# Attention bias moved from TensorE to VectorE, with expert weight slots, load order and fixed expert count rearranged

A Trainium2 kernel in raw Bass, reviewed for correctness before it was run.

## The reference

~~~python
import math
import jax, jax.numpy as jnp
from jax import lax
import numpy as np
D_MODEL = 2048
BATCH = 1
SEQ = 256
DEPTH = 2
CHUNK = 64
D_MIX = D_MODEL
N_MIXERS = 4
GROUP_W = D_MIX // N_MIXERS
LRU_HEADS = 4
LRU_BLOCK = GROUP_W // LRU_HEADS
LRU_CONV = 4
LRU_C = 8.0
SCONV_W = 3
GLA_HEADS = 4
GLA_DK = GROUP_W // (2 * GLA_HEADS)
GLA_DV = GROUP_W // GLA_HEADS
GLA_RANK = 16
GLA_TAU = 16.0
ATT_HEADS = 4
ATT_HD = GROUP_W // ATT_HEADS
ATT_PREV_CHUNKS = 8
ATT_BAND = ATT_PREV_CHUNKS + 1
REL_CLIP = 256
N_GROUPS = 4
EXPERTS_PER_GROUP = 4
N_EXPERTS = N_GROUPS * EXPERTS_PER_GROUP
TOP_K = 2
D_EXPERT = D_MODEL // 4
LN_EPS = 1e-5
RMS_EPS = 1e-6
DN_ALPHA = (2 * DEPTH) ** 0.25
DN_BETA = (8 * DEPTH) ** -0.25
IN_SPLITS = (GROUP_W, GROUP_W,
             GROUP_W, GROUP_W, GROUP_W,
             GLA_HEADS * GLA_DK, GLA_HEADS * GLA_DK, GROUP_W, GROUP_W, GLA_RANK,
             GROUP_W, GROUP_W, GROUP_W)
D_IN = sum(IN_SPLITS)
SPLIT_POINTS = tuple(int(p) for p in np.cumsum(IN_SPLITS)[:-1])
kernel_name = 'hybrid_parallel_mixers_hier_moe_deepnorm'
def layer_norm(x, g, b):
    xf = x.astype(jnp.float32)
    mu = jnp.mean(xf, -1, keepdims=True)
    var = jnp.mean(jnp.square(xf - mu), -1, keepdims=True)
    return ((xf - mu) * lax.rsqrt(var + LN_EPS)).astype(x.dtype) * g + b
def causal_dwconv(x, w):
    k, c = w.shape
    return lax.conv_general_dilated(x, w[:, None, :].astype(x.dtype), window_strides=(1,),
                                    padding=[(k - 1, 0)],
                                    dimension_numbers=('NWC', 'WIO', 'NWC'),
                                    feature_group_count=c)
def rg_lru(u, w_a, b_a, w_x, b_x, lam):
    bn, s, _ = u.shape
    ub = u.reshape(bn, s, LRU_HEADS, LRU_BLOCK)
    r = jax.nn.sigmoid(jnp.einsum('bshi,hij->bshj', ub, w_a).reshape(bn, s, GROUP_W) + b_a)
    i = jax.nn.sigmoid(jnp.einsum('bshi,hij->bshj', ub, w_x).reshape(bn, s, GROUP_W) + b_x)
    log_a = (-LRU_C * r.astype(jnp.float32)) * jax.nn.softplus(-lam.astype(jnp.float32))
    a = jnp.exp(log_a)
    mult = jnp.sqrt(-jnp.expm1(2.0 * log_a))
    bterm = mult * (i * u).astype(jnp.float32)
    def combine(c1, c2):
        a1, b1 = c1
        a2, b2 = c2
        return a1 * a2, a2 * b1 + b2
    _, h = lax.associative_scan(combine, (a, bterm), axis=1)
    return h.astype(u.dtype)
def gla(q, k, v, g, a_lr, w_a2, b_a2, norm_w):
    f32 = jnp.float32
    bn, s, _ = q.shape
    nc = s // CHUNK
    q = q.reshape(bn, nc, CHUNK, GLA_HEADS, GLA_DK).astype(f32) * (GLA_DK ** -0.5)
    k = k.reshape(bn, nc, CHUNK, GLA_HEADS, GLA_DK).astype(f32)
    v = v.reshape(bn, nc, CHUNK, GLA_HEADS, GLA_DV).astype(f32)
    log_alpha = jax.nn.log_sigmoid((a_lr @ w_a2 + b_a2).astype(f32)) / GLA_TAU
    log_alpha = log_alpha.reshape(bn, nc, CHUNK, GLA_HEADS, GLA_DK)
    bcum = jnp.cumsum(log_alpha, axis=2)
    b_last = bcum[:, :, -1]
    q_dec = q * jnp.exp(bcum)
    k_inv = k * jnp.exp(-bcum)
    k_end = k * jnp.exp(b_last[:, :, None] - bcum)
    scores = jnp.einsum('bnthk,bnshk->bnhts', q_dec, k_inv)
    causal = jnp.tril(jnp.ones((CHUNK, CHUNK), dtype=bool))
    scores = jnp.where(causal, scores, 0.0)
    o_intra = jnp.einsum('bnhts,bnshv->bnthv', scores, v)
    chunk_kv = jnp.einsum('bnshk,bnshv->nbhkv', k_end, v)
    decay = jnp.exp(b_last).transpose(1, 0, 2, 3)
    def step(state, inp):
        d, kv = inp
        return state * d[..., None] + kv, state
    s0 = jnp.zeros((bn, GLA_HEADS, GLA_DK, GLA_DV), f32)
    _, prev = lax.scan(step, s0, (decay, chunk_kv))
    o_inter = jnp.einsum('bnthk,nbhkv->bnthv', q_dec, prev)
    o = o_intra + o_inter
    o = o * lax.rsqrt(jnp.mean(o * o, -1, keepdims=True) + RMS_EPS)
    o = o.reshape(bn, s, GROUP_W).astype(g.dtype) * norm_w
    return o * jax.nn.silu(g)
def chunk_local_attention(q, k, v, rel_bias):
    f32 = jnp.float32
    bn, s, _ = q.shape
    nc = s // CHUNK
    q = q.reshape(bn, nc, CHUNK, ATT_HEADS, ATT_HD)
    k = k.reshape(bn, nc, CHUNK, ATT_HEADS, ATT_HD)
    v = v.reshape(bn, nc, CHUNK, ATT_HEADS, ATT_HD)
    pad = ((0, 0), (ATT_PREV_CHUNKS, 0), (0, 0), (0, 0), (0, 0))
    kp = jnp.pad(k, pad)
    vp = jnp.pad(v, pad)
    band_idx = jnp.arange(nc)[:, None] + jnp.arange(ATT_BAND)[None, :]
    kb = kp[:, band_idx].reshape(bn, nc, ATT_BAND * CHUNK, ATT_HEADS, ATT_HD)
    vb = vp[:, band_idx].reshape(bn, nc, ATT_BAND * CHUNK, ATT_HEADS, ATT_HD)
    scores = jnp.einsum('bnqhd,bnkhd->bnhqk', q, kb).astype(f32) * (ATT_HD ** -0.5)
    qpos = jnp.arange(CHUNK)
    kpos = jnp.arange(ATT_BAND * CHUNK) - ATT_PREV_CHUNKS * CHUNK
    rel_idx = jnp.clip(qpos[:, None] - kpos[None, :], -REL_CLIP, REL_CLIP) + REL_CLIP
    bias = rel_bias[:, rel_idx].astype(f32)
    valid = (jnp.arange(nc)[:, None] - ATT_PREV_CHUNKS + jnp.arange(ATT_BAND)[None, :]) >= 0
    valid = jnp.repeat(valid, CHUNK, axis=1)
    scores = jnp.where(valid[None, :, None, None, :], scores + bias, -jnp.inf)
    p = jax.nn.softmax(scores, axis=-1).astype(v.dtype)
    o = jnp.einsum('bnhqk,bnkhd->bnqhd', p, vb)
    return o.reshape(bn, s, GROUP_W)
def hier_moe(x, w_rg, b_rg, w_re, b_re, w_gate, w_up, w_down):
    f32 = jnp.float32
    bn, s, d = x.shape
    xt = x.reshape(-1, d)
    g_prob = jax.nn.softmax((xt @ w_rg).astype(f32) + b_rg.astype(f32), axis=-1)
    g_val, g_idx = lax.top_k(g_prob, 1)
    e_logits = ((xt @ w_re).astype(f32) + b_re.astype(f32)).reshape(-1, N_GROUPS, EXPERTS_PER_GROUP)
    g_onehot = jax.nn.one_hot(g_idx[:, 0], N_GROUPS, dtype=f32)
    e_in_group = jnp.einsum('tg,tge->te', g_onehot, e_logits)
    e_val, e_loc = lax.top_k(e_in_group, TOP_K)
    e_w = jax.nn.softmax(e_val, axis=-1) * g_val
    e_idx = g_idx * EXPERTS_PER_GROUP + e_loc
    combine = jnp.sum(jax.nn.one_hot(e_idx, N_EXPERTS, dtype=f32) * e_w[..., None], axis=1)
    combine = combine.astype(x.dtype)
    out = jnp.zeros_like(xt)
    for e in range(N_EXPERTS):
        h = jax.nn.silu(xt @ w_gate[e]) * (xt @ w_up[e])
        out = out + combine[:, e:e + 1] * (h @ w_down[e])
    return out.reshape(bn, s, d)
def setup_inputs(seed: int = 0) -> dict:
    key = jax.random.key(seed)
    ks = jax.random.split(key, 32)
    f32 = jnp.float32
    L = DEPTH
    def nrm(k, shape, scale):
        return jax.random.normal(k, shape, f32) * scale
    a_c = jax.random.uniform(ks[9], (L, GROUP_W), f32, 0.9, 0.999)
    a_base = a_c ** (1.0 / LRU_C)
    lru_lam = jnp.log(a_base) - jnp.log1p(-a_base)
    return {
        'x': nrm(ks[0], (BATCH, SEQ, D_MODEL), 1.0),
        'ln0_g': 1.0 + nrm(ks[1], (D_MODEL,), 0.02),
        'ln0_b': nrm(ks[2], (D_MODEL,), 0.02),
        'w_in': nrm(ks[3], (L, D_MODEL, D_IN), D_MODEL ** -0.5),
        'conv_a_w': nrm(ks[4], (L, LRU_CONV, GROUP_W), LRU_CONV ** -0.5),
        'conv_a_b': nrm(ks[5], (L, GROUP_W), 0.02),
        'lru_wa': nrm(ks[6], (L, LRU_HEADS, LRU_BLOCK, LRU_BLOCK), LRU_BLOCK ** -0.5),
        'lru_ba': nrm(ks[7], (L, GROUP_W), 0.02),
        'lru_wx': nrm(ks[8], (L, LRU_HEADS, LRU_BLOCK, LRU_BLOCK), LRU_BLOCK ** -0.5),
        'lru_bx': nrm(ks[10], (L, GROUP_W), 0.02),
        'lru_lam': lru_lam,
        'conv_b_w': nrm(ks[11], (L, SCONV_W, GROUP_W), SCONV_W ** -0.5),
        'gla_wa2': nrm(ks[12], (L, GLA_RANK, GLA_HEADS * GLA_DK), GLA_RANK ** -0.5),
        'gla_ba2': nrm(ks[13], (L, GLA_HEADS * GLA_DK), 0.02),
        'gla_norm_w': 1.0 + nrm(ks[14], (L, GROUP_W), 0.02),
        'att_rel_bias': nrm(ks[15], (L, ATT_HEADS, 2 * REL_CLIP + 1), 0.1),
        'w_out': nrm(ks[16], (L, D_MIX, D_MODEL), DN_BETA * D_MIX ** -0.5),
        'ln1_g': 1.0 + nrm(ks[17], (L, D_MODEL), 0.02),
        'ln1_b': nrm(ks[18], (L, D_MODEL), 0.02),
        'w_rg': nrm(ks[19], (L, D_MODEL, N_GROUPS), D_MODEL ** -0.5),
        'b_rg': nrm(ks[20], (L, N_GROUPS), 0.01),
        'w_re': nrm(ks[21], (L, D_MODEL, N_EXPERTS), D_MODEL ** -0.5),
        'b_re': nrm(ks[22], (L, N_EXPERTS), 0.01),
        'w_gate': nrm(ks[23], (L, N_EXPERTS, D_MODEL, D_EXPERT), D_MODEL ** -0.5),
        'w_up': nrm(ks[24], (L, N_EXPERTS, D_MODEL, D_EXPERT), D_MODEL ** -0.5),
        'w_down': nrm(ks[25], (L, N_EXPERTS, D_EXPERT, D_MODEL), DN_BETA * D_EXPERT ** -0.5),
        'ln2_g': 1.0 + nrm(ks[26], (L, D_MODEL), 0.02),
        'ln2_b': nrm(ks[27], (L, D_MODEL), 0.02),
    }
def reference(x, ln0_g, ln0_b, w_in, conv_a_w, conv_a_b, lru_wa, lru_ba, lru_wx, lru_bx, lru_lam,
              conv_b_w, gla_wa2, gla_ba2, gla_norm_w, att_rel_bias, w_out, ln1_g, ln1_b,
              w_rg, b_rg, w_re, b_re, w_gate, w_up, w_down, ln2_g, ln2_b):
    h = layer_norm(x, ln0_g, ln0_b)
    for l in range(DEPTH):
        z = h @ w_in[l]
        (a_x, a_g, b_b, b_c, b_h, c_q, c_k, c_v, c_g, c_a, d_q, d_k, d_v) = jnp.split(z, SPLIT_POINTS, axis=-1)
        u = causal_dwconv(a_x, conv_a_w[l]) + conv_a_b[l]
        y_a = rg_lru(u, lru_wa[l], lru_ba[l], lru_wx[l], lru_bx[l], lru_lam[l]) * jax.nn.gelu(a_g)
        y_b = b_b * causal_dwconv(b_c * b_h, conv_b_w[l])
        y_c = gla(c_q, c_k, c_v, c_g, c_a, gla_wa2[l], gla_ba2[l], gla_norm_w[l])
        y_d = chunk_local_attention(d_q, d_k, d_v, att_rel_bias[l])
        mix = jnp.concatenate([y_a, y_b, y_c, y_d], axis=-1) @ w_out[l]
        h = layer_norm(DN_ALPHA * h + mix, ln1_g[l], ln1_b[l])
        ffn = hier_moe(h, w_rg[l], b_rg[l], w_re[l], b_re[l], w_gate[l], w_up[l], w_down[l])
        h = layer_norm(DN_ALPHA * h + ffn, ln2_g[l], ln2_b[l])
    return h
_drawn_inputs = setup_inputs
def setup_inputs(seed=0):
    import zlib
    import numpy as np
    out = dict(_drawn_inputs(seed))
    spreads = {}
    factors = {'conv_a_b': 3.297,
     'lru_ba': 64.0,
     'lru_bx': 59.693,
     'gla_wa2': 3.016,
     'gla_ba2': 8.0,
     'gla_norm_w': 8.0,
     'att_rel_bias': 8.0,
     'b_rg': 8.0,
     'b_re': 25.691}
    for name, (base, spread) in spreads.items():
        noise = np.random.default_rng([zlib.crc32(name.encode()), seed]).standard_normal(out[name].shape)
        drawn = base * np.exp(spread * noise) if base else spread * noise
        out[name] = __import__('jax').numpy.asarray(drawn.astype(out[name].dtype))
    for name, factor in factors.items():
        out[name] = (out[name] * factor).astype(out[name].dtype)
    return out
~~~

## The kernel before

This version passed the check below.

Parts that the change does not touch are left out, as marked.

~~~python
from contextlib import ExitStack
import itertools
import numpy as np
import concourse.bass as bass
from concourse import mybir
F32 = mybir.dt.float32
F32R = mybir.dt.float32r
I32 = mybir.dt.int32
U32 = mybir.dt.uint32
ALU = mybir.AluOpType
ACT = mybir.ActivationFunctionType
AX = mybir.AxisListType
P = 128
BLK = 32
KB = 256
BIG = 3.0e38
NEG = -1.0e30
W_IN = [("cqk", 2560), ("ax", 0), ("cv", 3072), ("dq", 4112), ("dk", 4624), ("cg", 3584), ("dv", 5136),
        ("ag", 512), ("bc", 1536), ("bh", 2048), ("bb", 1024)]
TOKEN_MAJOR = ("cv", "dv")
C_A = 4096
RANK = 16
MIX_K = (8, 0, 12, 4)
ROWS = {"conv_a_w": (0, 16), "conv_a_b": (16, 4), "lru_ba": (20, 4), "lru_bx": (24, 4), "lru_lam": (28, 4),
        "conv_b_w": (32, 12), "gla_ba2": (44, 2), "gla_norm_w": (46, 4)}
NROWS = 50
# ... lines 27 to 31 left out
def trunk(nc, x, ln0_g, ln0_b, w_in, conv_a_w, conv_a_b, lru_wa, lru_ba, lru_wx, lru_bx, lru_lam, conv_b_w,
          gla_wa2, gla_ba2, gla_norm_w, att_rel_bias, w_out, ln1_g, ln1_b, w_rg, b_rg, w_re, b_re,
          w_gate, w_up, w_down, ln2_g, ln2_b, out):
    _, T, D = x.shape
    L, E = w_gate.shape[0], w_gate.shape[1]
    F = w_gate.shape[3]
    KD = D // P
    KF = F // P
    NT = T // P
    CH = 64
    HEADS = 4
    G = w_rg.shape[2]
    NR = G + E
    NB_MAX = 2 * T // BLK + E
    N_IN = len(W_IN)
    N_OUT = D // 512
    NQ = 4 * (N_IN + N_OUT)
    UNITS = 6
    AHEAD = 3
    SLOTS = 10
    PER_E = 6
    FIXED = 2
    AHEAD_OF = {24: 0, 44: 1, 54: 2, 57: 3}
    assert NQ % UNITS == 0 and T == 256 and D == 2048 and F == 512
    ALPHA = float((2 * L) ** 0.25)
    LN_EPS, RMS_EPS = 1e-5, 1e-6
    LRU_C, TAU = 8.0, 16.0
    ctx = ExitStack()
    with ctx:
        def sb(name, shape, dt=F32):
            return ctx.enter_context(nc.sbuf_tensor(name, shape, dt))
        def semaphore(name):
            return ctx.enter_context(nc.semaphore(name))
        def signal(name, per_layer):
            return Signal(semaphore(name), per_layer)
        h = sb("h", [P, NT, D])
        room_at = (nc.sbuf_base + 31) // 32 * 32
        room = sb("room", [P, 184 * KB])
        spare = sb("spare", [P, 16 * KB])
        ring_at, arena_at = room_at, room_at + 96 * 1024
        SLOT_KIB = (None, 64, 80, 112, 0, 16, 128, 32, 48, 96)
        def part(name, shape, at):
            return nc.alloc_sbuf_tensor_at(name, shape, F32R, offset=at)
        def area(kib, words):
            return room[:, (96 + kib) * KB:(96 + kib) * KB + words]
        def unit(kib):
            return area(kib, 1024)
        def late(kib, words):
            return room[:, (64 + kib) * KB:(64 + kib) * KB + words]
        def blocks(ap, n):
            return ap.rearrange("p (b t) -> p b t", b=n)
        hT_hi = part("hT_hi", [P, KD, T], arena_at)
        hT_lo = part("hT_lo", [P, KD, T], arena_at + 16 * 1024)
        w_hi = [part(f"w_hi_{i}", [P, 4, 512], at) for i, at in enumerate(
            (arena_at + 32 * 1024, arena_at + 40 * 1024, ring_at + 48 * 1024, ring_at + 56 * 1024))]
        w_lo = [part(f"w_lo_{i}", [P, 4, 512], ring_at + 8 * 1024 * i) for i in range(UNITS)]
        hT = late(0, KD * T).rearrange("p (k t) -> p k t", k=KD)
        r_u, r_r, r_i, r_t = (late(4 * i, 1024) for i in range(4))
# ... lines 90 to 123 left out
        marked, weighed = (area(51, 4 * BLK)[:, i * NT * BLK:(i + 1) * NT * BLK].rearrange("p (t s) -> p t s", t=NT)
                           for i in range(2))
        slot_weight = area(51, 4 * BLK + 1)[:, 4 * BLK:4 * BLK + 1]
        wide = area(74, D)
        hmid, sgate, hmT = area(82, P), area(82, 2 * P)[:, P:2 * P], area(87, 2 * P)[:, P:2 * P]
        hot = area(87, NT * BLK).rearrange("p (t s) -> p t s", t=NT)
        block_iota = area(87, 3 * BLK)[:, 2 * BLK:3 * BLK]
        place_iota = area(87, 4 * BLK)[:, 3 * BLK:4 * BLK]
        par_rows = area(60, P)
        ident, ones, before, anti = sb("ident", [P, P]), sb("ones", [P, P]), sb("before", [P, P]), sb("anti", [P, P])
        causal = sb("causal", [P, P])
        par = sb("par", [P, L, NROWS])
        cs, csn = sb("cs", [P, L, 4]), sb("csn", [P, L, 4])
        sp = sb("sp", [P, 4, L * 4])
        lnc = sb("lnc", [P, 1 + 2 * L, 2, KD])
        fold = sb("fold", [P, 32])
        below = sb("below", [P, 4, 4])
        iota = sb("iota", [P, BLK])
        limits = sb("limits", [P, T // BLK - 1])
        slot_of = sb("slot_of", [P, 1])
        stats = sb("stats", [P, NT, 4, 6])
        mv = sb("mv", [P, NT, 2])
        rstd = sb("rstd", [P, NT, 2])
        sums, mean_neg, eps_col = sb("sums", [P, NT, 5]), sb("mean_neg", [P, NT]), sb("eps_col", [P, 1])
        nmax, rsum = sb("nmax", [P, 2, HEADS]), sb("rsum", [P, 2, HEADS])
        blast = sb("blast", [P, 8])
        br = sb("br", [P, NR])
# ... lines 151 to 166 left out
        M = small(294, (3, NT, 16))
# ... lines 168 to 179 left out
        ps = ctx.enter_context(nc.psum_tensor("ps", [P, 8, 512], F32))
# ... lines 181 to 191 left out
        w_loaded = [semaphore(f"w_loaded_{i}") for i in range(UNITS)]
        w_rounded, w_split, w_used = (signal(n, NQ) for n in ("w_rounded", "w_split", "w_used"))
        unit_loaded = [semaphore(f"unit_loaded_{s}") for s in range(SLOTS)]
        x_loaded = [[semaphore(f"x_loaded_{t}{i}") for i in range(2)] for t in range(NT)]
        par_loaded, lnc_loaded, lnc0_loaded = semaphore("par_loaded"), semaphore("lnc_loaded"), semaphore("lnc0_loaded")
        mask_ready = signal("mask_ready", 1)
        small_loaded, bias_loaded = signal("small_loaded", 16 * 5), signal("bias_loaded", 16)
        pads_ready = semaphore("pads_ready")
        router_loaded = signal("router_loaded", 16 * 4)
        lru_loaded = signal("lru_loaded", 16 * 2)
        gb_in_loaded = semaphore("gb_in_loaded")
        gb1_loaded = signal("gb1_loaded", 32)
        stored = semaphore("stored")
        consts = semaphore("consts")
        par_T, par_ready = semaphore("par_T"), semaphore("par_ready")
        sp_in, sp_exp, cs_ready = semaphore("sp_in"), semaphore("sp_exp"), semaphore("cs_ready")
        eps_ready = semaphore("eps_ready")
        sc_last, last_added, std_last = (
            signal("sc_last", 4 * NT), signal("last_added", 4 * NT), signal("std_last", NT))
        var_ready, std_ready = semaphore("var_ready"), semaphore("std_ready")
        xn_ready = [semaphore(f"xn_ready_{t}") for t in range(NT)]
        xnT_done, hT_act, hT_dve = (semaphore(n) for n in ("xnT_done", "hT_act", "hT_dve"))
        h_ready = semaphore("h_ready")
# ... lines 215 to 234 left out
        fold_ready = semaphore("fold_ready")
# ... lines 236 to 238 left out
        weighed_ready, place_done, y_rest = semaphore("weighed_ready"), semaphore("place_done"), semaphore("y_rest")
# ... lines 240 to 242 left out
        hot_ready, xrow_done, xrow_ready, xT_done, xe_ready, gu_done, sg_ready, hm_ready, hmT_done, hmT_ready = (
            semaphore(n) for n in ("hot_ready", "xrow_done", "xrow_ready", "xT_done", "xe_ready", "gu_done",
                                   "sg_ready", "hm_ready", "hmT_done", "hmT_ready"))
        y_done, y_ready, place_ready, sc_done, added = (
            semaphore(n) for n in ("y_done", "y_ready", "place_ready", "sc_done", "added"))
        gu_quarter, y_half = [semaphore(f"gu_quarter_{i}") for i in range(3)], semaphore("y_half")
# ... lines 249 to 265 left out
        def _(eng):
            def load_quarter(l, n):
                s, q = n // 4, n % 4
                if s < N_IN:
                    c0 = W_IN[s][1]
                    src = w_in[l, :, c0:c0 + 512].rearrange("(p k) n -> p k n", k=KD)[:, 4 * q:4 * q + 4, :]
                else:
                    c0, k0 = (s - N_IN) * 512, MIX_K[q]
                    src = w_out[l, :, c0:c0 + 512].rearrange("(k p) n -> p k n", p=P)[:, k0:k0 + 4, :]
                if n >= UNITS:
                    eng.wait_ge(w_used.sem, w_used.at(l, n - UNITS + 1))
                eng.dma_start(w_raw(n % UNITS), src).then_inc(w_loaded[n % UNITS], 16)
            def load_entry(l):
                if l:
                    last_block = expert_row(eng, 3, E - 1)
                    eng.wait_ge(y_half, last_block)
                for n in range(2):
                    load_quarter(l, n)
                if l:
                    eng.wait_ge(y_done, last_block)
                for n in range(2, UNITS):
                    load_quarter(l, n)
                if l == 0:
                    for v in range(2 * L):
                        for m in range(2):
                            src = ((ln1_g, ln1_b), (ln2_g, ln2_b))[v % 2][m][v // 2]
                            eng.dma_start(lnc[:, v + 1, m, :], src.rearrange("(p k) -> p k", k=KD)).then_inc(lnc_loaded, 16)
                    for m in range(1, L):
                        load_parameters(eng, m)
                eng.wait_ge(pads_ready, l + 1)
                for c in range(4):
# ... lines 297 to 306 left out
            def load_unit(l, u):
                e, i = u // PER_E, u % PER_E
                if u == SLOTS:
                    eng.wait_ge(rows_zero.sem, rows_zero.at(l, 1))
                    eng.dma_start(gain_1, ln1_g[l:l + 1].to_broadcast([P, D])).then_inc(gb1_loaded.sem, 16)
                    eng.dma_start(shift_rows[0:P:BLK, :], ln1_b[l].rearrange("(c n) -> c n", c=4)).then_inc(gb1_loaded.sem, 16)
                if e == FIXED and i == 0:
                    eng.wait_ge(tab_ready.sem, tab_ready.at(l, 1))
                if e >= FIXED and i == 0:
                    expert_regs["number"] = expert_row(eng, 2, e)
                if u >= SLOTS:
                    if u == SLOTS:
                        eng.wait_ge(tab_first.sem, tab_first.at(l, 1))
                    if u == SLOTS or (u - SLOTS) % PER_E == 0:
                        expert_regs["last_block"] = expert_row(eng, 3, (u - SLOTS) // PER_E)
                    eng.wait_ge((*gu_quarter, gu_done, y_half, y_done)[(u - SLOTS) % PER_E], expert_regs["last_block"])
                elif u == 1:
                    eng.wait_ge(lru_done.sem, lru_done.at(l, 1))
                elif u == 2:
                    eng.wait_ge(mix_split.sem, mix_split.at(l, 4))
                elif u == 3:
                    eng.wait_ge(w_used.sem, w_used.at(l, 4 * N_IN))
                elif u == 4:
                    eng.wait_ge(w_used.sem, w_used.at(l, NQ - 4))
                elif u == 5:
                    eng.wait_ge(w_used.sem, w_used.at(l, NQ - 2))
                elif u == 7:
                    eng.wait_ge(w_used.sem, w_used.at(l, NQ))
                if i < 4:
                    for m, w in enumerate((w_gate, w_up)):
                        src = weights(w, l, e).rearrange("(p k) n -> p k n", k=KD)
                        eng.dma_start(unit_gu(u)[:, m], src[:, 4 * i:4 * i + 4, :]).then_inc(unit_loaded[u % SLOTS], 16)
                else:
                    src = weights(w_down, l, e).rearrange("(k p) n -> p k n", p=P)
# ... lines 341 to 352 left out
            for l in range(L):
# ... lines 354 to 359 left out
                src = bass.AP(tensor=rb.tensor, offset=rb.offset + P + 1,
                              ap=[[1, P], [att_rel_bias.shape[2], HEADS], [1, T]])
                eng.dma_start(blocks(a_H, HEADS), src).then_inc(bias_loaded.sem, 16)
                for n in range(18, 40):
                    load_quarter(l, n)
                    if n in AHEAD_OF:
                        load_unit(l, AHEAD_OF[n])
                eng.wait_ge(att_pT.sem, att_pT.at(l, 1))
                eng.dma_start(wr[:, :, 0:G], w_rg[l].rearrange("(p k) g -> p k g", k=KD)).then_inc(router_loaded.sem, 16)
                eng.dma_start(wr[:, :, G:NR], w_re[l].rearrange("(p k) g -> p k g", k=KD)).then_inc(router_loaded.sem, 16)
                eng.dma_start(br[:, 0:G], b_rg[l:l + 1].to_broadcast([P, G])).then_inc(router_loaded.sem, 16)
                eng.dma_start(br[:, G:NR], b_re[l:l + 1].to_broadcast([P, E])).then_inc(router_loaded.sem, 16)
                for n in range(40, NQ):
                    load_quarter(l, n)
                    if n in AHEAD_OF:
                        load_unit(l, AHEAD_OF[n])
                for u in range(4, PER_E * E):
                    load_unit(l, u)
                if l + 1 < L:
                    load_entry(l + 1)
                else:
                    eng.wait_ge(y_done, expert_row(eng, 3, E - 1))
                    load_vectors(ln2_g[l], ln2_b[l])
            eng.wait_ge(h_ready, NT * L + 1)
            eng.dma_start(out[0, 0:P, :], h[:, 0, :]).then_inc(stored, 16)
            for i in range(2):
                sl = slice(i * D // 2, (i + 1) * D // 2)
                eng.wait_ge(h_ready, NT * L + 2 + i)
                eng.dma_start(out[0, P:T, sl], h[:, 1, sl]).then_inc(stored, 16)
            eng.wait_ge(stored, 16 * 3)
        def var_count(n, t):
            return NT * ((n + 1) // 2) + t + 1
        @block.gpsimd
        def _(eng):
            for t in (ident, before, anti):
                eng.memset(t[:], 0.0)
            eng.memset(causal[:], 1.0)
            eng.memset(ones[:], 1.0)
            eng.memset(carry[:], 0.0)
            eng.drain()
            eng.affine_select(out=ident[:], in_=ident[:], compare_op=ALU.not_equal, fill=1.0, base=0,
                              pattern=[[-1, P]], channel_multiplier=1)
            eng.affine_select(out=anti[:], in_=anti[:], compare_op=ALU.not_equal, fill=1.0, base=-(P - 1),
                              pattern=[[1, P]], channel_multiplier=1)
            eng.affine_select(out=before[:], in_=before[:], compare_op=ALU.is_ge, fill=1.0, base=0,
                              pattern=[[-1, P]], channel_multiplier=1)
            eng.affine_select(out=causal[:], in_=causal[:], compare_op=ALU.is_ge, fill=0.0, base=0,
                              pattern=[[1, P]], channel_multiplier=-1)
            eng.iota(iota[:], pattern=[[1, BLK]], base=0, channel_multiplier=0,
                     allow_small_or_imprecise_dtypes=True)
            eng.iota(limits[:], pattern=[[BLK, T // BLK - 1]], base=BLK, channel_multiplier=0,
                     allow_small_or_imprecise_dtypes=True)
            eng.iota(first_key[:], pattern=[[-1, 16]], base=15, channel_multiplier=0,
                     allow_small_or_imprecise_dtypes=True)
            eng.memset(below[:], 1.0)
            eng.drain()
            eng.affine_select(out=below[:], in_=below[:], compare_op=ALU.is_gt, fill=0.0, base=0,
                              pattern=[[1, 4], [-1, 4]], channel_multiplier=0)
            for e in range(FIXED):
                eng.memset(first_key[:, e:e + 1], 1000.0 * (FIXED - e))
            eng.affine_select(out=causal[:, CH:P], in_=causal[:, CH:P], compare_op=ALU.is_ge, fill=0.0, base=-CH,
                              pattern=[[0, CH]], channel_multiplier=1).then_inc(consts, 1)
            def affine(vectors):
                for t in range(NT):
# ... lines 424 to 427 left out
            for l in range(L):
                eng.wait_ge(xnT_done, (l + 1) * 8)
                eng.memset(c_scT, 0.0).then_inc(sc_zero.sem, 1)
                eng.wait_ge(bias_loaded.sem, bias_loaded.at(l, 16))
                eng.memset(blocks(a_H, HEADS)[0:CH, :, 0:CH], NEG).then_inc(mask_ready.sem, 1)
                eng.wait_ge(gb_in_loaded, 32 * (l + 1))
                eng.wait_ge(w_used.sem, w_used.at(l, 21))
                affine(gb_in)
                if l + 1 < L:
# ... lines 437 to 440 left out
        def _(eng):
            def round_w(l, n):
                if n >= 4:
                    eng.wait_ge(w_used.sem, w_used.at(l, n - 3))
                eng.wait_ge(w_loaded[n % UNITS], 16 * (l * (NQ // UNITS) + n // UNITS + 1))
                eng.activation(w_hi[n % 4][:], w_raw(n % UNITS), ACT.Copy).then_inc(w_rounded.sem, 1)
            def root(n, t):
                eng.wait_ge(var_ready, var_count(n, t))
# ... lines 449 to 488 left out
            for l in range(L):
# ... lines 490 to 492 left out
                def evacuate(s, dst, func=ACT.Copy, scale=1.0):
                    b = 2 * (s % 2)
                    eng.wait_ge(w_used.sem, w_used.at(l, 4 * s + 4))
                    for i in range(2):
                        eng.activation(dst[:, i * 512:i * 512 + 512], ps[:, b + i, :], func, scale=scale
# ... lines 498 to 505 left out
                eng.drain()
                eng.activation(c_t1, c_t1, ACT.Ln, bias=1.0).then_inc(la_ln.sem, 1)
                rounds(9, 10)
                if l == 0:
                    eng.wait_ge(sp_in, 1)
                    eng.activation(sp[:, 1, :], sp[:, 1, :], ACT.Exp).then_inc(sp_exp, 1)
                rounds(10, 11)
                eng.wait_ge(bc_ready.sem, bc_ready.at(l, 1))
# ... lines 514 to 548 left out
                eng.wait_ge(u_ready.sem, u_ready.at(l, 1))
                evacuate(4, a_kT)
                eng.wait_ge(om_ready.sem, om_ready.at(l, 1))
                eng.activation(r_t, r_t, ACT.Sqrt).then_inc(mult_ready.sem, 1)
# ... lines 553 to 555 left out
                eng.wait_ge(ms_done.sem, ms_done.at(l, 1))
                eng.activation(c_rs, banks(6, 2), ACT.Identity, bias=RMS_EPS, scale=1.0 / P)
                eng.drain()
                eng.activation(c_rs, c_rs, ACT.Sqrt).then_inc(ms_sqrt.sem, 1)
                rounds(25, 28)
                evacuate(5, c_g, ACT.Silu)
                rounds(28, 30)
                eng.wait_ge(att_max.sem, att_max.at(l, 1))
                for hd in range(HEADS):
                    eng.activation(a_P[:, hd, 0:P], ps[:, 4 + hd, 0:P], ACT.Exp, bias=nmax[:, 0, hd:hd + 1],
                                   accum_out=rsum[:, 0, hd:hd + 1])
                    last = eng.activation(a_P[:, hd, P:384], ps[:, 4 + hd, P:384], ACT.Exp, bias=nmax[:, 1, hd:hd + 1],
                                          accum_out=rsum[:, 1, hd:hd + 1])
                last.then_inc(att_exp.sem, 1)
                rounds(30, 32)
                evacuate(6, a_v)
                rounds(32, 34)
                eng.wait_ge(gla_done.sem, gla_done.at(l, 1))
                eng.wait_ge(att_pT.sem, att_pT.at(l, 1))
                eng.activation(a_PT, ps[:, 4:8, 0:384], ACT.Copy).then_inc(att_pTs.sem, 1)
                rounds(34, 36)
# ... lines 577 to 591 left out
                rounds(43, 47)
                eng.wait_ge(w_used.sem, w_used.at(l, 4 * N_IN))
                round_mix(12)
                eng.wait_ge(mixb_ready.sem, mixb_ready.at(l, 2))
# ... lines 596 to 617 left out
                eng.wait_ge(ex_in.sem, ex_in.at(l, 1))
                eng.activation(ex, ex, ACT.Exp).then_inc(ex_ready.sem, 1)
                def copy_of(done, count, dst, b, ready):
                    eng.wait_ge(done, count)
# ... lines 622 to 625 left out
                with eng.Fori(0, nb) as j:
                    g = g0 + j
                    eng.wait_ge(gu_done, g + 1)
                    eng.activation(sgate, ps[:, 0, 0:P], ACT.Silu).then_inc(sg_ready, 1)
                    copy_of(xrow_done, g + 1, xrow, 3, xrow_ready)
# ... lines 631 to 653 left out
        def _(eng):
# ... lines 655 to 678 left out
            for l in range(L):
                def project(s, first, end, between=None):
                    name, b = W_IN[s][0], 2 * (s % 2)
                    if first == 0 and s >= 2:
                        eng.wait_ge(z_evac.sem, z_evac.at(l, 2 * (s - 2) + 2))
                    for q in range(first, end):
# ... lines 685 to 687 left out
                        for ks, o in itertools.product(parts, range(2 if name in TOKEN_MAJOR else 4)):
# ... lines 689 to 702 left out
                            if between and (q, o) in between:
                                between[q, o]()
                        last.then_inc(w_used.sem, 1)
                project(0, 0, 4)
                if l == 0:
# ... lines 708 to 761 left out
                project(5, 0, 1)
                def gla_head(hd):
                    b, r0 = hd // 2, (hd % 2) * 64
                    for t in range(NT):
# ... lines 766 to 768 left out
                        for n in (2 * t, 2 * t + 1):
                            if n:
                                o0 = b * T + n * CH
                                last = eng.matmul(ps[:, 4 + hd % 2, o0:o0 + CH], c_state[r0:r0 + 64, n - 1, b, :],
                                                  c_qd[r0:r0 + 64, b * T + n * CH:b * T + n * CH + CH],
                                                  start=False, stop=(n % 2 == 1))
                    return last
                eng.wait_ge(state_ready.sem, state_ready.at(l, 1))
                gla_head(0)
                project(5, 1, 2, {(1, 1): lambda: gla_head(1)})
                gla_head(2)
                project(5, 2, 3, {(2, 1): lambda: gla_head(3).then_inc(go_done.sem, 1)})
                eng.wait_ge(sq_ready.sem, sq_ready.at(l, 1))
                for b in range(2):
                    last = eng.matmul(ps[:, 6 + b, :], ones[:], c_sq[:, b * 512:b * 512 + 512], start=True, stop=True)
                last.then_inc(ms_done.sem, 1)
                project(5, 3, 4)
                project(6, 0, 4)
                eng.wait_ge(mask_ready.sem, mask_ready.at(l, 1))
                eng.wait_ge(rs_done.sem, rs_done.at(l, 1))
                eng.wait_ge(z_evac.sem, z_evac.at(l, 10))
                qT, kT, band = blocks(a_qT, 4), blocks(a_kT, 4), blocks(a_H, 4)
                for hd in range(HEADS):
                    for t in range(NT):
                        for sbk in range(t + 1):
                            o = ps[:, 4 + hd, (t + sbk) * P:(t + sbk) * P + P]
                            eng.matmul(o, qT[:, hd, t * P:t * P + P], kT[:, hd, sbk * P:sbk * P + P], start=True, stop=False)
                            last = eng.matmul(o, band[:, hd, (t - sbk) * P:(t - sbk) * P + P], anti[:],
                                              start=False, stop=True)
                last.then_inc(att_scores.sem, 1)
                project(7, 0, 4)
                eng.wait_ge(att_prob.sem, att_prob.at(l, 1))
                for hd in range(HEADS):
                    for c in range(3):
                        last = eng.transpose(ps[:, 4 + hd, c * P:c * P + P], a_P[:, hd, c * P:c * P + P], ident[:])
                last.then_inc(att_pT.sem, 1)
                project(8, 0, 2)
                eng.wait_ge(att_pTs.sem, att_pTs.at(l, 1))
                eng.wait_ge(z_evac.sem, z_evac.at(l, 14))
                v = blocks(a_v, NT)
                for hd in range(HEADS):
                    o = ps[:, 4 + hd // 2, (hd % 2) * T:(hd % 2) * T + T]
                    eng.matmul(o, v[:, 0, hd * P:hd * P + P], a_PT[:, hd, 0:T], start=True, stop=False)
                    last = eng.matmul(o[:, P:T], v[:, 1, hd * P:hd * P + P], a_PT[:, hd, T:384], start=False, stop=True)
                last.then_inc(att_o.sem, 1)
# ... lines 814 to 834 left out
                for c in range(N_OUT):
                    s = N_IN + c
                    b = 2 * (s % 2)
                    if c == 0:
                        eng.wait_ge(z_evac.sem, z_evac.at(l, 2 * (N_IN - 1)))
                    elif c >= 2:
                        eng.wait_ge(res_add.sem, res_add.at(l, 2 * (c - 2) + 2))
# ... lines 842 to 851 left out
                    if c < N_OUT - 1:
                        for q in range(4):
                            if c == 0:
                                eng.wait_ge(mix_split.sem, mix_split.at(l, q + 1))
                            elif c == 1 and q == 0:
                                eng.wait_ge(mixb_ready.sem, mixb_ready.at(l, 2))
                            half(q, 0)
                            half(q, 1).then_inc(w_used.sem, 1)
                    else:
                        for q in range(4):
                            last = half(q, 0)
                        last.then_inc(out_first.sem, 1)
                        for q in range(4):
                            if q == 3:
                                turn_half(0)
                            half(q, 1).then_inc(w_used.sem, 1)
                    if c == 1:
                        eng.wait_ge(wr_ready.sem, wr_ready.at(l, 1))
                        eng.matmul(ps[:, 7, 0:NR], ones[:], wb_sum[:, 0:NR], start=True, stop=True).then_inc(wb_done.sem, 1)
                eng.wait_ge(fold_ready, 1)
                router(0)
# ... lines 873 to 878 left out
                eng.matmul(ps[:, 1, 32:48], ones[:], M[:, 2, 0, :], start=False, stop=False)
                eng.matmul(ps[:, 1, 32:48], ones[:], M[:, 2, 1, :], start=False, stop=True).then_inc(ranks_done.sem, 1)
                keep_busy(4, 7)
                def gather(ready, count, done):
# ... lines 883 to 922 left out
                def expert_block(g, first_unit):
# ... lines 924 to 927 left out
                    for i in range(4):
# ... lines 929 to 937 left out
                        if i < 3:
                            last.then_inc(gu_quarter[i], 1)
                    last.then_inc(gu_done, 1)
                    gather(hot_ready, g + 1, xrow_done)
                    scatter(g, 0)
                    eng.wait_ge(hm_ready, g + 1)
                    eng.transpose(ps[:, 1, 0:P], hmid, ident[:]).then_inc(hmT_done, 1)
                    turn_rows(xrow_ready, g + 1, xT_done)
                    eng.wait_ge(hmT_ready, g + 1)
                    for f in range(KF):
# ... lines 948 to 955 left out
                        if f == 1:
                            last.then_inc(y_half, 1)
                            scatter(g, 1)
                            place_block(g)
# ... lines 960 to 985 left out
        def _(eng):
            def tt(o, a, b, op):
                return eng.tensor_tensor(o, a, b, op)
            def ts(o, a, s1, s2, op0, op1=None):
                return eng.tensor_scalar(o, a, s1, s2, op0, op1) if op1 is not None else eng.tensor_scalar(o, a, s1, None, op0)
            def split_w(l, n):
# ... lines 992 to 994 left out
            def variance(t, eps):
                eng.drain()
                eng.bn_aggr(mv[:, t, :], stats[:, t, :, :].rearrange("p c s -> p (c s)"))
                eng.drain()
                ts(rstd[:, t, 1:2], mv[:, t, 1:2], eps, None, ALU.add).then_inc(var_ready, 1)
            def normalize(n, t):
                eng.wait_ge(std_ready, var_count(n, t))
# ... lines 1002 to 1046 left out
            def softplus():
# ... lines 1048 to 1068 left out
                ts(cs[:], s3, LRU_C, None, ALU.mult)
                ts(csn[:], s3, -LRU_C, None, ALU.mult).then_inc(cs_ready, 1)
            eng.wait_ge(consts, 1)
            eng.tensor_reduce(fold[:], ident[:].rearrange("p (c n) -> p n c", c=4), AX.X, ALU.add).then_inc(fold_ready, 1)
            eng.drain()
            tt(t32[:, 0].rearrange("p t e -> p (t e)"), fold[:], iota[:], ALU.mult)
            eng.drain()
            eng.tensor_reduce(slot_of[:], t32[:, 0].rearrange("p t e -> p (t e)"), AX.X, ALU.add)
            for l in range(L):
# ... lines 1078 to 1184 left out
                eng.wait_ge(z_evac.sem, z_evac.at(l, 12))
                eng.wait_ge(rs_done.sem, rs_done.at(l, 1))
                eng.wait_ge(h_ready, (l + 1) * NT)
                for b in range(4):
                    last = eng.scalar_tensor_tensor(mixT[:, 8 + b, :], c_rs[:, bank_order(b) * T:bank_order(b) * T + T],
                                                    column("gla_norm_w", b),
                                                    c_g[:, b * T:b * T + T], ALU.mult, ALU.mult)
                last.then_inc(gla_done.sem, 1)
                eng.wait_ge(att_scores.sem, att_scores.at(l, 1))
                eng.tensor_reduce(nmax[:, 0, :], ps[:, 4:8, 0:P], AX.X, ALU.max, negate=True)
                eng.tensor_reduce(nmax[:, 1, :], ps[:, 4:8, P:384], AX.X, ALU.max, negate=True).then_inc(att_max.sem, 1)
                splits(30, 32)
                eng.wait_ge(att_exp.sem, att_exp.at(l, 1))
                eng.reciprocal(rsum[:], rsum[:])
                eng.drain()
                for hd in range(HEADS):
                    ts(a_P[:, hd, 0:P], a_P[:, hd, 0:P], rsum[:, 0, hd:hd + 1], None, ALU.mult)
                    last = ts(a_P[:, hd, P:384], a_P[:, hd, P:384], rsum[:, 1, hd:hd + 1], None, ALU.mult)
                last.then_inc(att_prob.sem, 1)
                splits(32, 37)
# ... lines 1205 to 1207 left out
                def rest_mix(n, k):
                    eng.wait_ge(mix_rounded.sem, mix_rounded.at(l, n))
                    tt(mix_lo[k][:], mixT[:, k:k + 4, :], mix_hi[k][:].bitcast(F32), ALU.subtract
                       ).then_inc(mix_split.sem, 1)
                splits(37, 39)
                rest_mix(1, 8)
# ... lines 1214 to 1230 left out
                splits(46, 47)
                eng.wait_ge(w_used.sem, w_used.at(l, 4 * N_IN))
                for i in range(2):
                    tt(mixT[:, 4 + 2 * i:6 + 2 * i, :].rearrange("p k t -> p (k t)"), b_cv[:, i * 512:i * 512 + 512],
# ... lines 1235 to 1244 left out
                for c in range(N_OUT - 1):
                    splits(49 + 4 * c, min(51 + 4 * c, NQ))
                    eng.wait_ge(w_used.sem, w_used.at(l, 4 * (N_IN + c) + 4))
                    residual(c, 0)
                    splits(51 + 4 * c, min(52 + 4 * c, NQ))
                    residual(c, 1)
                    splits(52 + 4 * c, min(53 + 4 * c, NQ))
                    if c == 0:
# ... lines 1253 to 1259 left out
                        tt(wr, wr, gain, ALU.mult)
                        eng.tensor_reduce(wb_sum, wb.rearrange("p k n -> p n k"), AX.X, ALU.add).then_inc(wr_ready.sem, 1)
                    elif c == 2:
                        eng.wait_ge(wb_done.sem, wb_done.at(l, 1))
# ... lines 1264 to 1267 left out
                normalize(2 * l + 1, 0)
                eng.wait_ge(w_used.sem, w_used.at(l, NQ))
                residual(N_OUT - 1, 1)
                variance(1, LN_EPS)
# ... lines 1272 to 1309 left out
                eng.drain()
                eng.tensor_reduce(ex[:, :, 4:5], gap.rearrange("p t g e -> p t (g e)"), AX.X, ALU.add).then_inc(ex_in.sem, 1)
                eng.wait_ge(ranks_done.sem, ranks_done.at(l, 1))
                counts = ps[:, 1, 0:NT * 16].rearrange("p (t e) -> p t e", t=NT)
# ... lines 1314 to 1319 left out
                eng.drain()
                eng.tensor_reduce(tab[:, 0, :], over[:], AX.X, ALU.add)
                eng.drain()
                eng.scalar_tensor_tensor(key, tab[:, 0, :], 16.0, first_key[:], ALU.mult, ALU.add)
                ts(tab[:, 0, :], tab[:, 0, :], 1.0, None, ALU.add)
                eng.drain()
                eng.tensor_reduce(total[:, 0, :], tab[:, 0, :], AX.X, ALU.add)
                eng.tensor_copy(tab[:, 1, 0:1], carry[:])
                tt(tab[:, 1, 1:2], tab[:, 0, 0:1], carry[:], ALU.add)
                eng.drain()
                eng.tensor_copy(tabi[:, 0:2, 0:FIXED], tab[:, 0:2, 0:FIXED])
                tt(tabi[:, 3, 0:FIXED], tab[:, 0, 0:FIXED], tab[:, 1, 0:FIXED], ALU.add)
                eng.tensor_copy(tabi[:, 4, 0:1], total[:, 0, :])
                eng.scalar_tensor_tensor(tabi[:, 5, 0:1], total[:, 0, :], 1.0, carry[:], ALU.subtract, ALU.add
                                         ).then_inc(tab_first.sem, 1)
                tt(sorted_by, key.rearrange("p (o n) -> p o n", o=1).to_broadcast([P, 16, 16]),
                   key.rearrange("p (e o) -> p e o", o=1).to_broadcast([P, 16, 16]), ALU.is_gt)
                eng.drain()
                tt(sorted_blocks, sorted_by, tab[:, 0:1, :].to_broadcast([P, 16, 16]), ALU.mult)
                eng.drain()
                def take_rows(done, count):
# ... lines 1341 to 1405 left out
                tt(y_lo[:], shift_rows, y_hi[:].bitcast(F32), ALU.subtract)
                ts(place[:], slot_of[:].to_broadcast([P, T]), 0.0, None, ALU.is_equal).then_inc(place_ready, 1)
                eng.wait_ge(tab_first.sem, tab_first.at(l, 1))
                g0, nb = expert_row(eng, 1, 0), expert_row(eng, 4, 0)
# ... lines 1410 to 1425 left out
                eng.tensor_copy(tabi[:, 0:3, FIXED:], tabf[:, :, FIXED:])
                tt(tabi[:, 3, FIXED:], tabf[:, 0, FIXED:], tabf[:, 1, FIXED:], ALU.add).then_inc(tab_ready.sem, 1)
                with eng.Fori(0, nb - 1) as j:
                    g = g0 + j
# ... lines 1430 to 1472 left out
_INS = ['x', 'ln0_g', 'ln0_b', 'w_in', 'conv_a_w', 'conv_a_b', 'lru_wa', 'lru_ba', 'lru_wx', 'lru_bx', 'lru_lam',
        'conv_b_w', 'gla_wa2', 'gla_ba2', 'gla_norm_w', 'att_rel_bias', 'w_out', 'ln1_g', 'ln1_b', 'w_rg', 'b_rg',
        'w_re', 'b_re', 'w_gate', 'w_up', 'w_down', 'ln2_g', 'ln2_b']
def kernel(**inputs):
# ... lines 1477 to 1482 left out
    for name in _INS:
        a = _np.ascontiguousarray(inputs[name])
        arrays[f"in_{name}_dram"] = a
        args.append(nc.dram_tensor(f"in_{name}_dram", a.shape, _mybir.dt.from_np(a.dtype), kind="ExternalInput").ap())
    args.append(nc.dram_tensor("out_0_dram", inputs["x"].shape, _mybir.dt.float32, kind="ExternalOutput").ap())
# ... lines 1488 to 1491 left out
~~~

## The change

The relative-position bias was added to the attention scores by a second matmul against an exchange matrix. It is now added by VectorE, which reads the Hankel bias tile backwards while it moves the scores from PSUM into `a_P`, so the `anti` constant and its matmuls disappear. The slots of units 2 to 5 are permuted so that the ring region under the first weight quarters holds gate/up units at the end of a layer. All six quarters of the next layer can then load once `gu_done` arrives. A third expert joins the fixed prefix, so its weights can be fetched before the sorted table is ready.

~~~diff
--- before.py
+++ after.py
@@ -49,10 +49,10 @@
     UNITS = 6
     AHEAD = 3
     SLOTS = 10
     PER_E = 6
-    FIXED = 2
-    AHEAD_OF = {24: 0, 44: 1, 54: 2, 57: 3}
+    FIXED = 3
+    AHEAD_OF = {24: 0, 44: 1, 54: 5, 57: 4}
     assert NQ % UNITS == 0 and T == 256 and D == 2048 and F == 512
     ALPHA = float((2 * L) ** 0.25)
     LN_EPS, RMS_EPS = 1e-5, 1e-6
     LRU_C, TAU = 8.0, 16.0
@@ -68,9 +68,9 @@
         room_at = (nc.sbuf_base + 31) // 32 * 32
         room = sb("room", [P, 184 * KB])
         spare = sb("spare", [P, 16 * KB])
         ring_at, arena_at = room_at, room_at + 96 * 1024
-        SLOT_KIB = (None, 64, 80, 112, 0, 16, 128, 32, 48, 96)
+        SLOT_KIB = (None, 64, 16, 0, 112, 80, 128, 32, 48, 96)
         def part(name, shape, at):
             return nc.alloc_sbuf_tensor_at(name, shape, F32R, offset=at)
         def area(kib, words):
             return room[:, (96 + kib) * KB:(96 + kib) * KB + words]
@@ -129,9 +129,9 @@
         hot = area(87, NT * BLK).rearrange("p (t s) -> p t s", t=NT)
         block_iota = area(87, 3 * BLK)[:, 2 * BLK:3 * BLK]
         place_iota = area(87, 4 * BLK)[:, 3 * BLK:4 * BLK]
         par_rows = area(60, P)
-        ident, ones, before, anti = sb("ident", [P, P]), sb("ones", [P, P]), sb("before", [P, P]), sb("anti", [P, P])
+        ident, ones, before = sb("ident", [P, P]), sb("ones", [P, P]), sb("before", [P, P])
         causal = sb("causal", [P, P])
         par = sb("par", [P, L, NROWS])
         cs, csn = sb("cs", [P, L, 4]), sb("csn", [P, L, 4])
         sp = sb("sp", [P, 4, L * 4])
@@ -277,15 +277,13 @@
                 eng.dma_start(w_raw(n % UNITS), src).then_inc(w_loaded[n % UNITS], 16)
             def load_entry(l):
                 if l:
                     last_block = expert_row(eng, 3, E - 1)
-                    eng.wait_ge(y_half, last_block)
-                for n in range(2):
+                    eng.wait_ge(gu_done, last_block)
+                for n in range(UNITS):
                     load_quarter(l, n)
                 if l:
                     eng.wait_ge(y_done, last_block)
-                for n in range(2, UNITS):
-                    load_quarter(l, n)
                 if l == 0:
                     for v in range(2 * L):
                         for m in range(2):
                             src = ((ln1_g, ln1_b), (ln2_g, ln2_b))[v % 2][m][v // 2]
@@ -321,15 +319,15 @@
                         expert_regs["last_block"] = expert_row(eng, 3, (u - SLOTS) // PER_E)
                     eng.wait_ge((*gu_quarter, gu_done, y_half, y_done)[(u - SLOTS) % PER_E], expert_regs["last_block"])
                 elif u == 1:
                     eng.wait_ge(lru_done.sem, lru_done.at(l, 1))
+                elif u == 5:
+                    eng.wait_ge(mix_split.sem, mix_split.at(l, 4))
+                elif u == 4:
+                    eng.wait_ge(w_used.sem, w_used.at(l, 4 * N_IN))
+                elif u == 3:
+                    eng.wait_ge(w_used.sem, w_used.at(l, NQ - 4))
                 elif u == 2:
-                    eng.wait_ge(mix_split.sem, mix_split.at(l, 4))
-                elif u == 3:
-                    eng.wait_ge(w_used.sem, w_used.at(l, 4 * N_IN))
-                elif u == 4:
-                    eng.wait_ge(w_used.sem, w_used.at(l, NQ - 4))
-                elif u == 5:
                     eng.wait_ge(w_used.sem, w_used.at(l, NQ - 2))
                 elif u == 7:
                     eng.wait_ge(w_used.sem, w_used.at(l, NQ))
                 if i < 4:
@@ -372,9 +370,9 @@
                 for n in range(40, NQ):
                     load_quarter(l, n)
                     if n in AHEAD_OF:
                         load_unit(l, AHEAD_OF[n])
-                for u in range(4, PER_E * E):
+                for u in (3, 2, *range(6, PER_E * E)):
                     load_unit(l, u)
                 if l + 1 < L:
                     load_entry(l + 1)
                 else:
@@ -390,18 +388,16 @@
         def var_count(n, t):
             return NT * ((n + 1) // 2) + t + 1
         @block.gpsimd
         def _(eng):
-            for t in (ident, before, anti):
+            for t in (ident, before):
                 eng.memset(t[:], 0.0)
             eng.memset(causal[:], 1.0)
             eng.memset(ones[:], 1.0)
             eng.memset(carry[:], 0.0)
             eng.drain()
             eng.affine_select(out=ident[:], in_=ident[:], compare_op=ALU.not_equal, fill=1.0, base=0,
                               pattern=[[-1, P]], channel_multiplier=1)
-            eng.affine_select(out=anti[:], in_=anti[:], compare_op=ALU.not_equal, fill=1.0, base=-(P - 1),
-                              pattern=[[1, P]], channel_multiplier=1)
             eng.affine_select(out=before[:], in_=before[:], compare_op=ALU.is_ge, fill=1.0, base=0,
                               pattern=[[-1, P]], channel_multiplier=1)
             eng.affine_select(out=causal[:], in_=causal[:], compare_op=ALU.is_ge, fill=0.0, base=0,
                               pattern=[[1, P]], channel_multiplier=-1)
@@ -561,11 +557,11 @@
                 evacuate(5, c_g, ACT.Silu)
                 rounds(28, 30)
                 eng.wait_ge(att_max.sem, att_max.at(l, 1))
                 for hd in range(HEADS):
-                    eng.activation(a_P[:, hd, 0:P], ps[:, 4 + hd, 0:P], ACT.Exp, bias=nmax[:, 0, hd:hd + 1],
+                    eng.activation(a_P[:, hd, 0:P], a_P[:, hd, 0:P], ACT.Exp, bias=nmax[:, 0, hd:hd + 1],
                                    accum_out=rsum[:, 0, hd:hd + 1])
-                    last = eng.activation(a_P[:, hd, P:384], ps[:, 4 + hd, P:384], ACT.Exp, bias=nmax[:, 1, hd:hd + 1],
+                    last = eng.activation(a_P[:, hd, P:384], a_P[:, hd, P:384], ACT.Exp, bias=nmax[:, 1, hd:hd + 1],
                                           accum_out=rsum[:, 1, hd:hd + 1])
                 last.then_inc(att_exp.sem, 1)
                 rounds(30, 32)
                 evacuate(6, a_v)
@@ -783,19 +779,17 @@
                     last = eng.matmul(ps[:, 6 + b, :], ones[:], c_sq[:, b * 512:b * 512 + 512], start=True, stop=True)
                 last.then_inc(ms_done.sem, 1)
                 project(5, 3, 4)
                 project(6, 0, 4)
-                eng.wait_ge(mask_ready.sem, mask_ready.at(l, 1))
                 eng.wait_ge(rs_done.sem, rs_done.at(l, 1))
                 eng.wait_ge(z_evac.sem, z_evac.at(l, 10))
-                qT, kT, band = blocks(a_qT, 4), blocks(a_kT, 4), blocks(a_H, 4)
+                qT, kT = blocks(a_qT, 4), blocks(a_kT, 4)
                 for hd in range(HEADS):
                     for t in range(NT):
                         for sbk in range(t + 1):
                             o = ps[:, 4 + hd, (t + sbk) * P:(t + sbk) * P + P]
-                            eng.matmul(o, qT[:, hd, t * P:t * P + P], kT[:, hd, sbk * P:sbk * P + P], start=True, stop=False)
-                            last = eng.matmul(o, band[:, hd, (t - sbk) * P:(t - sbk) * P + P], anti[:],
-                                              start=False, stop=True)
+                            last = eng.matmul(o, qT[:, hd, t * P:t * P + P], kT[:, hd, sbk * P:sbk * P + P],
+                                              start=True, stop=True)
                 last.then_inc(att_scores.sem, 1)
                 project(7, 0, 4)
                 eng.wait_ge(att_prob.sem, att_prob.at(l, 1))
                 for hd in range(HEADS):
@@ -1190,10 +1184,15 @@
                                                     column("gla_norm_w", b),
                                                     c_g[:, b * T:b * T + T], ALU.mult, ALU.mult)
                 last.then_inc(gla_done.sem, 1)
                 eng.wait_ge(att_scores.sem, att_scores.at(l, 1))
-                eng.tensor_reduce(nmax[:, 0, :], ps[:, 4:8, 0:P], AX.X, ALU.max, negate=True)
-                eng.tensor_reduce(nmax[:, 1, :], ps[:, 4:8, P:384], AX.X, ALU.max, negate=True).then_inc(att_max.sem, 1)
+                eng.wait_ge(mask_ready.sem, mask_ready.at(l, 1))
+                band = blocks(a_H, HEADS)
+                tt(a_P[:, :, 0:P], ps[:, 4:8, 0:P], band[:, :, P - 1::-1], ALU.add)
+                tt(a_P[:, :, P:384], ps[:, 4:8, P:384], band[:, :, ::-1], ALU.add)
+                eng.drain()
+                eng.tensor_reduce(nmax[:, 0, :], a_P[:, :, 0:P], AX.X, ALU.max, negate=True)
+                eng.tensor_reduce(nmax[:, 1, :], a_P[:, :, P:384], AX.X, ALU.max, negate=True).then_inc(att_max.sem, 1)
                 splits(30, 32)
                 eng.wait_ge(att_exp.sem, att_exp.at(l, 1))
                 eng.reciprocal(rsum[:], rsum[:])
                 eng.drain()
@@ -1325,8 +1324,9 @@
                 eng.drain()
                 eng.tensor_reduce(total[:, 0, :], tab[:, 0, :], AX.X, ALU.add)
                 eng.tensor_copy(tab[:, 1, 0:1], carry[:])
                 tt(tab[:, 1, 1:2], tab[:, 0, 0:1], carry[:], ALU.add)
+                eng.scalar_tensor_tensor(tab[:, 1, 2:3], tab[:, 0, 0:1], carry[:], tab[:, 0, 1:2], ALU.add, ALU.add)
                 eng.drain()
                 eng.tensor_copy(tabi[:, 0:2, 0:FIXED], tab[:, 0:2, 0:FIXED])
                 tt(tabi[:, 3, 0:FIXED], tab[:, 0, 0:FIXED], tab[:, 1, 0:FIXED], ALU.add)
                 eng.tensor_copy(tabi[:, 4, 0:1], total[:, 0, :])
~~~

## The check

The check is the build for the chip, then a run in the instruction-level simulator with its race detector on. The run must end, and the outputs must be finite and agree with the reference within bounds. The ways it can end:

A. it passes
B. a data race: two accesses to the same memory (SBUF, PSUM or DRAM) that nothing orders, a PSUM bank conflict among them
C. a semaphore race: a wait that different increments can meet, or an increment or clear that is not ordered with a wait and can change what the wait sees
D. deadlock or hang: instructions wait on each other for ever, whether the build finds the cycle, the simulator stops, or the run times out
E. NaN or inf turns up in an output or on the way
F. wrong values: finite, but they differ from the reference by more than the check allows
G. a read of memory that was never written or still holds another tile's data, or an access out of bounds
H. the build refuses the kernel: no space, an operand or instruction that the hardware rules do not allow, or a check of the builder such as low-precision accumulation
I. the chip stops the program with an error

## The review, before the run

**Bias algebra.** The DMA gives `a_H[p,h,j] = rb[129+p+j]`. The old matmul produced `band[127-n, off+m] = rb[256+off+m-n]`.
- For columns 0:128, `band[:, :, P - 1::-1]` gives j = 127-n, hence rb[256+m-n].
- For columns 128:384 with c = col-128, `::-1` gives j = 255-c, hence rb[384+m-c]. That is offset 128 for c < 128 and offset 0 after it.

Both match. The `NEG` block covers p < 64, j < 64. It now masks m < 64, n > 63 in both diagonal blocks and leaves the off-diagonal block alone (j ≥ 128).

**Lifetime of `a_H`.** Its last reader was TensorE before `att_scores`; it is now VectorE after it. Before `att_max`, ScalarE only evacuates `c_g` and rounds weights. The `c_g` evacuation could already run beside the old score matmuls, so it cannot share bytes with `a_H`. `evacuate(6, a_v)` comes after `att_max`. VectorE waits on `mask_ready`, which follows `bias_loaded` on GpSimd.

**`a_P` written earlier, by another engine.** VectorE has passed `z_evac` 12, `rs_done`, `h_ready` and `att_scores`, so earlier users of those bytes are done. `eng.drain()` separates the adds from the reduces, and `att_max` orders ScalarE's in-place exp. The hidden layout could still overlap `a_P` with `a_H`, which was legal before and would now corrupt the bias.

**Operands.** Each add has one PSUM and one SBUF input, within the Trainium skill's PSUM page rule of at most one PSUM tensor input. Step -1 is an ordinary VectorE step. Whether AP slicing accepts `P - 1::-1` is not visible; nothing else shown uses it. This line deserves the least trust.

**PSUM.** Each score region gets one matmul with `start=True, stop=True`. Three regions share a bank, but nothing accumulates, so cleared bits do no harm. The next writes to banks 4 to 7 wait on `att_prob`. `project(7)` uses banks 2 and 3.

**Slots.** The address/wait pairs move together:

| KiB | Old unit | New unit | Wait |
|---|---|---|---|
| 80 | 2 | 5 | `mix_split` 4 |
| 112 | 3 | 4 | `w_used` 44 |
| 0 | 4 | 3 | `w_used` 56 |
| 16 | 5 | 2 | `w_used` 58 |

Issue order is 0, 1, 5, 4, 3, 2, 6, so unit 6 still follows the `NQ - 2` wait. Each slot keeps its own semaphore and its sequence u, u+10, so counts are unchanged. Reuse still frees by `(u - SLOTS) % PER_E`, which is the index of the unit held. No new wait cycle appears.

**`load_entry`.** Units 90 to 95 sit in slots 0 to 5. Quarters 0 to 5 appear to occupy ring KiB 0 to 48, in place with `w_lo`. That range holds unit 93 (KiB 0), unit 92 (KiB 16) and unit 87 (KiB 32). All three are gate/up units, finished when `gu_done` reaches the last block. Units 94 and 95 now lie at 112 and 80. The `y_done` wait still precedes the remaining entry loads, and `hT_lo` is rewritten only after transposes that follow the last y. A hidden pad memset under 80 or 112 is the residual doubt.

**`FIXED = 3`.** Keys 3000, 2000 and 1000 cannot be overtaken, since other keys reach at most 16·7+15 = 127. The new `tab[:, 1, 2:3]` is tab0 + carry + tab1, written before the drain, so `tabi` rows 0, 1 and 3 are complete for e = 2 before `tab_first`. Unit 18 is the first to need `tab_ready`. Units 16 and 17 read row 3 of expert 1, which is fixed. The later write `tabi[:, 0:3, FIXED:]` avoids the published entries.

**Numerics.** The bias add is fp32, and -1e30 stays finite and exponentiates to 0. `a_P` is fully written before it is read.

Chances: A 74, B 6, C 1, D 2, E 1, F 6, G 2, H 7, I 1.

Forecast: A.

## The result

The version passed the check. It also gave the right result on a Trainium2 chip.

## An earlier try

An earlier version of this change read memory that it had not written, or went out of bounds:

~~~text
RuntimeError: Attempt to read data for sbuf tensor room (id: 7) accessed memory that's potentially conflicting with
  - mix_lo_8_65 (line 74, 
~~~

From that version to this one:

~~~diff
--- before.py
+++ after.py
@@ -1319,18 +1319,19 @@
                 eng.drain()
                 eng.tensor_reduce(tab[:, 0, :], over[:], AX.X, ALU.add)
                 eng.drain()
                 eng.scalar_tensor_tensor(key, tab[:, 0, :], 16.0, first_key[:], ALU.mult, ALU.add)
                 ts(tab[:, 0, :], tab[:, 0, :], 1.0, None, ALU.add)
                 eng.drain()
                 eng.tensor_reduce(total[:, 0, :], tab[:, 0, :], AX.X, ALU.add)
                 eng.tensor_copy(tab[:, 1, 0:1], carry[:])
                 tt(tab[:, 1, 1:2], tab[:, 0, 0:1], carry[:], ALU.add)
+                eng.scalar_tensor_tensor(tab[:, 1, 2:3], tab[:, 0, 0:1], carry[:], tab[:, 0, 1:2], ALU.add, ALU.add)
                 eng.drain()
                 eng.tensor_copy(tabi[:, 0:2, 0:FIXED], tab[:, 0:2, 0:FIXED])
                 tt(tabi[:, 3, 0:FIXED], tab[:, 0, 0:FIXED], tab[:, 1, 0:FIXED], ALU.add)
                 eng.tensor_copy(tabi[:, 4, 0:1], total[:, 0, :])
                 eng.scalar_tensor_tensor(tabi[:, 5, 0:1], total[:, 0, :], 1.0, carry[:], ALU.subtract, ALU.add
                                          ).then_inc(tab_first.sem, 1)
                 tt(sorted_by, key.rearrange("p (o n) -> p o n", o=1).to_broadcast([P, 16, 16]),
                    key.rearrange("p (e o) -> p e o", o=1).to_broadcast([P, 16, 16]), ALU.is_gt)
                 eng.drain()
~~~

## Which parts matter

Each of these was run through the same check:

- the change without its part at lines 133 to 282 (from `ident, ones, before, anti = sb("ident", [P, P]), sb("ones", [P, P]), s`) of the kernel before: deadlocked ("DeadlockException: Deadlock detected! / simulate(): machine quiescent with 10 timeline(s) still parked — deadlock: /   core 0 I-112: parked on SemWait { wait: SyncWait { sync_type: semaphore, id: 108, ant_name: Some("w_used"), wait_mode: sem_ge_imm, wait_value: Some(3), wait_reg: None }, receive_overhead_ns: 0 }")
- the change without its part at lines 286 to 376 (from `for n in range(2, UNITS):`) of the kernel before: failed with a data race ("RaceCondition: Single-core race (core 0) / WRITE(room) without proper synchronization with prior op WRITE(room) that updates w_loaded_2 to 16, but this WRITE only waited on w_loaded_2 >= 0. Both are SDMA packets (numbered per (queue, engine) ring, over the whole run, in the order their producers registered them): prior is packets on HWDGE queue of SP (qSPDynamicHW) engines 0,1,2,3,4,5,6,7,8,9,10,11,12,13,14,15 (#6 on engine 0); current is packets on HWDGE queue of SP (qSPDynamicHW) engines 0,1,2,3,4,5,6,7,8,9,10,11,12,13,14,15 (#10 on engine 0): same rin")

## Why

**Third fixed expert.** The prefix starts in `tab` row 1 are unrolled by hand. The kernel before wrote `tab[:, 1, 0:1]` and `tab[:, 1, 1:2]`, enough for `FIXED = 2`. With `FIXED = 3` the copy `eng.tensor_copy(tabi[:, 0:2, 0:FIXED], tab[:, 0:2, 0:FIXED])` also reads `tab[:, 1, 2]`.

The earlier try lacked only the line that writes this cell. It stopped on a read of `room` "potentially conflicting with" `mix_lo_8_65`. So the bytes read most likely still counted as another buffer's; the message is cut short and the place of `tab` is in lines left out. The message as printed does not name the reading instruction; the copy is its first reader in code order.

The added `scalar_tensor_tensor` computes (tab0[0] + carry) + tab0[1], the start of expert 2. It takes its inputs from row 0 and `carry`, not from `tab[:, 1, 1:2]` written just above, so it needs no drain between the two lines. The `eng.drain()` after it orders it before the copy, and `tab_first` is raised later.

The order of the prefix holds too. Its keys start at 3000, 2000 and 1000, while any other key is at most 16·7 + 12.

**Entry loads.** Both halves of `load_entry` must change together, and two runs show it.
- With the first loop left at `range(2)` and the second loop gone, quarters 2 to 5 are never loaded at entry. (That run also kept the `anti` allocation and the `y_half` wait, which layer 0 does not reach.) The run deadlocked with a waiter on `w_used` at 3. That value fits `load_quarter` for n = 8, which comes later in SP's code than the entry loads. In SP's order that load is now the first that could raise `w_loaded[2]`. Quarter 2's rounding waits for that increment, and the third `w_used` needs quarter 2. Reading the waiter as SP is an inference, since the message names no engine; the round of quarter 6 has the same wait value but stands behind quarter 2's.
- With the first loop at `range(UNITS)` and the second loop kept, quarters 2 to 5 are loaded twice. That run also put back the old waits of units 2 to 5 and the old order `range(4, PER_E * E)`, but the report concerns the entry loads. The race report names two writes of `room` on `w_loaded_2`, packets #6 and #10 on engine 0. They are four apart, which fits quarters 2, 3, 4, 5 and then 2 again.

**Why `gu_done` is enough.** Units 90 to 95 use slots 0 to 5. The new `SLOT_KIB` puts unit 93 at KiB 0 and unit 92 at KiB 16, and slot 7 at KiB 32 holds unit 87. These are gate/up units, so `gu_done` at the last block ends their reads. With the old table KiB 0 and 16 would hold units 94 and 95, down weights still being read then. That mix was not run. The location of `w_raw` is in lines left out; that it fills ring KiB 0 to 48 is inferred from `w_lo`.

**Slot waits.** Each wait moved with its address: 80 with `mix_split`, 112 with `w_used` 44, 0 with 56, 16 with 58. Unit 6 at KiB 128 has no wait of its own. It covers `w_hi` 0 and 1, last used by quarters 56 and 57, so it relies on coming after unit 2's wait for 58. The order `(3, 2, *range(6, PER_E * E))` keeps that. An order with unit 2 after unit 6 was not run.

**Attention bias.** The old product gave rb[256 + off + m - n], and the reversed slices give the same elements. `mask_ready` moved to VectorE, which now reads `a_H`. In the printed code only VectorE waits on `att_scores`. The place of `a_H` is in lines left out, so that every reuse of its bytes was ordered after VectorE's reads rests on the pass, not on reading. The explicit drain orders the adds before the maxima, `att_max` orders ScalarE's in-place exponentials, and `att_prob` orders the transposes that overwrite banks 4 to 7. No part of this was run alone.

The evidence does not isolate the slot permutation or the bias move. Both rest on the pass and on reading.

## On a chip

This version also gave the right result on a Trainium2 chip, so for that run nothing stayed open. A pass leaves real timing open in general: the Trainium skill's VectorE page says a same-engine read-after-write can be stale without a semaphore or an intervening operation. For the explicit `eng.drain()` between the adds and the maxima there are this chip run and the Trainium skill's PSUM page, which says that a drain waits for the engine to go fully idle.

## The review in hindsight

The forecast was right, and two steps carried it. The first was "written before the drain, so `tabi` rows 0, 1 and 3 are complete for e = 2 before `tab_first`". That is the cell whose absence stopped the earlier try. The second was placing units 93, 92 and 87 under the first six quarters and noting that all three are gate/up units, which shows why `gu_done` replaces `y_half` and `y_done` for the six quarters; the `y_done` wait stays before the other entry loads.

The ranking of risk was less good. "This line deserves the least trust" went to the slice `P - 1::-1`, a question of notation that the build settles. The fragile places were the hand-unrolled prefix in `tab` and the paired loops of `load_entry`. The review verified the first but did not say what its omission would read. It also did not say that the two loops must change as one: `range(2)` without the second loop starves quarter 2, and `range(UNITS)` with it loads quarters twice.

The slot table and the observation that unit 6 still follows the `NQ - 2` wait were exact.

## What to carry to other kernels

When a constant that sets a slice width grows, check every cell of the wider slice for a writer, above all where entries are filled by hand one at a time; in reused memory a missing one can mean a read of another buffer's bytes. When a load loop is split in two and one half is widened, check that every index is loaded exactly once: a missing load can end in a deadlock and a repeated one in a race.
